# A change to a kernel

A Trainium2 kernel in Tile. Each change is traced through the code before it is run; then its result is given, and at the end why.

## The inputs

From the reference program:

~~~python
D_MODEL = 1024
BATCH = 1
SEQ = 256
DEPTH = 1
N_HEADS = 8
HEAD_DIM = D_MODEL // (2 * N_HEADS)
V_DIM = 2 * HEAD_DIM
ATT_QK_WIDTH = N_HEADS * 2 * HEAD_DIM
ATT_V_WIDTH = N_HEADS * V_DIM
ROPE_DIM = HEAD_DIM // 4
ROPE_THETA = 500000.0
Q_BLOCK = 128
POOL_WINDOWS = (2, 4, 8, 16)
N_POOL_GROUPS = 4
POOL_GROUP_IN = 128
POOL_WIDTH = N_POOL_GROUPS * POOL_GROUP_IN
POOL_GROUP_OUT = D_MODEL // N_POOL_GROUPS
N_BRANCHES = 2
D_FF = 4 * D_MODEL
IN_WIDTH = 2 * ATT_QK_WIDTH + ATT_V_WIDTH + POOL_WIDTH + N_BRANCHES * D_MODEL
RMS_EPS = 1e-6
MEM_LEN = 256
HEAD_DIM_2 = 64
NSA_HEADS = D_MODEL // 128
NSA_KV_HEADS = NSA_HEADS // 4
NSA_GROUP = NSA_HEADS // NSA_KV_HEADS
NSA_WIDTH = NSA_HEADS * HEAD_DIM_2
NSA_KV_WIDTH = NSA_KV_HEADS * HEAD_DIM_2
CMP_BLOCK = 32
CMP_STRIDE = 16
CMP_HIDDEN = 2 * HEAD_DIM_2
SLC_BLOCK = 64
N_SELECT = 8
WINDOW = 256
NSA_QBLOCK = SLC_BLOCK
GLA_HEADS = 4
GLA_DK = 64
GLA_DV = 128
GLA_KEY_WIDTH = GLA_HEADS * GLA_DK
GLA_GATE_RANK = 16
def setup_inputs(seed=0):
    out = dict(first_inputs(seed))
    for name, value in second_inputs(seed + 1).items():
        if name != "x":
            out[name + "_2"] = value
    return out
def setup_inputs(seed=0):
    import zlib
    import numpy as np
    out = dict(_drawn_inputs(seed))
    spreads = {}
    factors = {'lam_k1': 3.466,
     'lam_q2': 3.657,
     'subln_g': 5.096,
     'norm_mlp_g': 2.691,
     'ln_mix_g_2': 3.661,
     'nsa_gate_b_2': 5.892,
     'cmp_pos_k_2': 8.0,
     'gla_b_alpha_2': 3.26,
     'gla_norm_g_2': 8.0,
     'ln_x_g_2': 8.0,
     'ln_mem_g_2': 8.0,
     'ln_ffn_g_2': 13.692,
     'conv_b_2': 18.196,
     'ln_final_g_2': 7.948,
     'cmp_pos_v_2': 3.666}
    for name, (base, spread) in spreads.items():
        noise = np.random.default_rng([zlib.crc32(name.encode()), seed]).standard_normal(out[name].shape)
        drawn = base * np.exp(spread * noise) if base else spread * noise
        out[name] = __import__('jax').numpy.asarray(drawn.astype(out[name].dtype))
    for name, factor in factors.items():
        out[name] = (out[name] * factor).astype(out[name].dtype)
    return out
~~~

## The kernel

This version passes the check below. Parts that the changes do not touch are left out, as marked.

~~~python
import math
from contextlib import ExitStack, contextmanager
import numpy as np
import concourse.bass as bass
import concourse.tile as tile
from concourse import mybir
F32 = mybir.dt.float32
F32R = mybir.dt.float32r
I32 = mybir.dt.int32
AF = mybir.ActivationFunctionType
OP = mybir.AluOpType
AX = mybir.AxisListType
PSUM = bass.MemoryType.PSUM
P = 128
S = 256
D = 1024
NT = 2
EPS = 1e-6
NEG = -1e30
LAM_INIT = 0.8 - 0.6 * math.exp(-0.3 * 0)
CH = 1024
def constants():
# ... lines 23 to 41 left out
    same = (p[:, None] // 64) == (p[None, :] // 64)
# ... lines 43 to 63 left out
CONSTS = constants()
GROUPS = (("invf",), ("band",),
          ("alibi", "slopes", "qtab", "cmpbias0", "cmpbias1", "cmprow", "glatri", "tri16", "rem16", "chunk16", "sel", "blk"), ("causal",))
BLOBS = [np.concatenate([CONSTS[n] for n in g], 1) for g in GROUPS]
def body(tc, I, C, out, dbg=None):
    nc = tc.nc
    V, A, G, PE, SP = nc.vector, nc.scalar, nc.gpsimd, nc.tensor, nc.sync
    es = ExitStack()
    def pool(stack, name, bufs=1, **kw):
        return stack.enter_context(tc.tile_pool(name=name, bufs=bufs, **kw))
    def later(n):
        return tc.high_priority(offset=-n)
    def dump(name, ap):
        if dbg is not None and name in dbg:
            SP.dma_start(dbg[name], ap)
# ... lines 79 to 87 left out
    mmp = pool(es, "mm", 2, space=PSUM)
    tpp = pool(es, "tp", 2, space=PSUM)
    def bcast_dram(src, n, off=0):
        return bass.AP(tensor=src.tensor, offset=src.offset + off, ap=[[0, P], [1, n]])
    cst = {}
    def load_consts(gi, pl, eng):
        names, blob = GROUPS[gi], BLOBS[gi]
        t = pl.tile([P, blob.shape[1]], F32, name=f"cst{gi}")
        eng.dma_start(t, C[gi])
        o = 0
        for n in names:
            w = CONSTS[n].shape[1]
            cst[n] = t[:, o:o + w]
            o += w
    x = xp.tile([P, NT, D], F32, name="x")
    xsrc = I["x"][0].rearrange("(t p) d -> p t d", p=P)
    neghalf = consts.tile([P, 8], F32, name="neghalf")
    V.memset(neghalf, -0.5)
    ones = consts.tile([P, P], F32, name="ones")
    G.memset(ones, 1.0)
    warm = consts.tile([P, 8], F32, name="warm")
    A.activation(warm, neghalf, AF.Sin)
    gnames = ("norm_attn_g", "norm_mlp_g", "final_norm_g", "ln_mix_g_2", "ln_x_g_2", "ln_mem_g_2", "ln_ffn_g_2")
    def load_gain(t, nm, eng=A):
        src = I[nm] if len(I[nm].shape) == 2 else I[nm].rearrange("(o n) -> o n", o=1)
        eng.dma_start(t, src.rearrange("o (k p) -> (o k) p", p=P))
    gin0 = consts.tile([8, P], F32, name="gin0")
# ... lines 115 to 117 left out
    ident = consts.tile([P, P], F32, name="ident")
    G.affine_select(ident, ones, [[1, P]], OP.is_equal, 0.0, base=0, channel_multiplier=-1)
    def gain(src, n=D, eng=G):
        t = gbcp.tile([P, D], F32, name="gain")
        eng.dma_start(t[:, :n], bcast_dram(src, n))
        return t
    def gains_T(gin, n):
        tp = tpp.tile([P, 4, P], F32, name="tp")
        PE.transpose(tp[:, 0, 0:n], gin, ident[0:n, 0:n])
        g = consts.tile([P, n], F32, name=f"gT{n}")
        ins = V.tensor_copy(g, tp[:, 0, 0:n]).ins
        return g, ins
    gate = []
    def split(hi, lo, src, sub=V):
        ia = A.activation(hi, src, AF.Copy)
        iv = sub.tensor_tensor(lo, src, hi.bitcast(F32), op=OP.subtract)
        return ia.ins, iv.ins
    def wchunk_fine(w, nk, n):
        raw = rawp.tile([P, CH], F32, name="raw")
        hi = hip.tile([P, CH], F32R, name="whi")
        lo = lop.tile([P, CH], F32R, name="wlo")
        for k in range(nk):
            SP.dma_start(raw[:, k * n:(k + 1) * n], w[k * P:(k + 1) * P, :])
        def at(k):
            sl = slice(k * n, (k + 1) * n)
            return split(hi[:, sl], lo[:, sl], raw[:, sl], V)
        return (hi.rearrange("p (k n) -> p k n", n=n), lo.rearrange("p (k n) -> p k n", n=n)), at
    def wchunk(srcs, nk, n, made=None):
        raw = rawp.tile([P, CH], F32, name="raw")
# ... lines 147 to 154 left out
        hi = hip.tile([P, CH], F32R, name="whi")
        lo = lop.tile([P, CH], F32R, name="wlo")
        with behind(gate):
            ends = split(hi[:, :nk * n], lo[:, :nk * n], raw[:, :nk * n])
        if made is not None:
            made.append(ends)
        return (hi[:, :nk * n].rearrange("p (k n) -> p k n", n=n),
                lo[:, :nk * n].rearrange("p (k n) -> p k n", n=n))
    def mm3(ps, sh, sl, mh, ml, start, stop):
        PE.matmul(ps, sh, mh, start=start, stop=False)
        PE.matmul(ps, sh, ml, start=False, stop=False)
        PE.matmul(ps, sl, mh, start=False, stop=stop)
    def mm_both(ps, sh, sl, both, start, stop):
        if start:
            PE.matmul(ps, sh, both, start=True, stop=False)
        PE.matmul(ps[:, 1, :], sl, both[:, 0, :], start=False, stop=False)
        if not start:
            PE.matmul(ps, sh, both, start=False, stop=stop)
    def join(dst, ps, scale=None):
        j = junkp.tile([P, S], F32, name="half", bufs=2)
        A.activation(j, ps[:, 1, :], AF.Copy, scale=1.0 if scale is None else scale)
        if scale is None:
            V.tensor_tensor(dst, ps[:, 0, :], j, op=OP.add)
        else:
            V.scalar_tensor_tensor(dst, ps[:, 0, :], scale, j, op0=OP.mult, op1=OP.add)
    def act_pair(slot):
        both = acts.tile([P, 8, 2, S], F32R, name=f"act{slot}")
        return both[:, :, 0, :], both[:, :, 1, :], both
    def rstd_of(ss, n, dim, r=None):
        if r is None:
            r = small.tile([P, 8], F32, name="rstd")
        if dim == 1:
            G.tensor_scalar(r[:, :n], ss[:, :n], EPS, None, op0=OP.add)
        else:
            G.tensor_scalar(r[:, :n], ss[:, :n], 1.0 / dim, EPS, op0=OP.mult, op1=OP.add)
        G.tensor_tensor(r[:, :n], r[:, :n], neghalf[:, :n], op=OP.pow)
        return r
    def mean_sq(src):
        ss = small.tile([P, 8], F32, name="ss")
        j = junkp.tile([P, D], F32, name="junk")
        A.activation(j, src, AF.Square, scale=D ** -0.5, accum_out=ss[:, 0:1])
        return ss
    def keep(nm):
        return consts.tile([P, 1], F32, name=nm)
    def rstd_row(src, nm):
        return rstd_of(mean_sq(src), 1, 1, keep(nm))
    def scaled(r, c, nm):
        o = keep(nm)
        G.tensor_scalar(o, r, c, None, op0=OP.mult)
        return o
    @contextmanager
    def behind(inss):
        with ExitStack() as st:
            for i in inss or ():
                st.enter_context(tc.issue_after(i))
            yield
    def gain_prod(src, g, t, b):
        ps = tpp.tile([P, 4, P], F32, name="tp")
        for j in range(4):
            PE.transpose(ps[:, j, :], src[:, (4 * b + j) * P:(4 * b + j + 1) * P], ident)
        p = junkp.tile([P, 4, P], F32, name="prod", bufs=2)
        i = V.tensor_tensor(p, ps, g[:, 4 * b:4 * b + 4, None].to_broadcast([P, 4, P]), op=OP.mult)
        return p, i.ins
    def gain_split(p, hl, t, k):
        h, l = (a[:, k:k + 2, t * P:(t + 1) * P] for a in hl[:2])
        return split(h, l, p[:, k % 4:k % 4 + 2, :])
    def gain_T(src, g, hl, t, halves=(0, 1)):
        for b in halves:
            p, _ = gain_prod(src, g, t, b)
            for k in (4 * b, 4 * b + 2):
                ends = gain_split(p, hl, t, k)
        return ends
    def rows_bc(pl, rs):
        ps = tpp.tile([P, 4, P], F32, name="tp")
        for t in range(NT):
            dg = junkp.tile([P, P], F32, name="diag", bufs=2)
            V.tensor_scalar(dg, ident, rs[t], None, op0=OP.mult)
            PE.matmul(ps[:, t, :], ones, dg, start=True, stop=True)
        o = pl.tile([P, S], F32, name="rbc")
        A.activation(o, ps[:, 0:2, :].rearrange("p t c -> p (t c)"), AF.Copy)
        return o
    def split_T(src, kts, hi, lo, t, scale=None):
        for b in range(0, kts, 4):
            n = min(4, kts - b)
            ps = tpp.tile([P, 4, P], F32, name="tp")
            for j in range(n):
                PE.transpose(ps[:, j, :], src[:, (b + j) * P:(b + j + 1) * P], ident)
            h = hi[:, b:b + n, t * P:(t + 1) * P]
            l = lo[:, b:b + n, t * P:(t + 1) * P]
            A.activation(h, ps[:, :n, :], AF.Copy, scale=1.0 if scale is None else scale)
            if scale is None:
                V.tensor_tensor(l, ps[:, :n, :], h.bitcast(F32), op=OP.subtract)
            else:
                V.scalar_tensor_tensor(l, ps[:, :n, :], scale, h.bitcast(F32), op0=OP.mult, op1=OP.subtract)
    def linB(hl, kts, srcs, n, evac, by_token=False, pre=(), banks=None, pairs=False):
        h, l = hl[:2]
        per = max(1, CH // n)
        ch = list(pre)
        for k0 in range(len(ch) * per, kts, per):
            nk = min(per, kts - k0)
            rows = (lambda ap: ap[:, :, k0:k0 + nk, :]) if pairs else (lambda ap: ap[k0 * P:(k0 + nk) * P, :])
            ch.append((k0, nk, wchunk([(rows(ap), off) for ap, off in srcs], nk, n)))
        bp, bn = banks or (mmp, "mm")
        ps = [bp.tile([P, 512], F32, name=bn) for _ in range(NT)]
        if by_token:
            order = [(c, t) for t in range(NT) for c in ch]
        else:
            order = [(c, t) for c in ch for t in range(NT)]
        for (k0, nk, (wh, wl)), t in order:
            sl = slice(t * P, (t + 1) * P)
            for j in range(nk):
                k = k0 + j
                mm3(ps[t][:, :n], h[:, k, sl], l[:, k, sl], wh[:, j, :], wl[:, j, :], k == 0, k == kts - 1)
            if k0 + nk == kts:
                evac(t, ps[t])
    def linA(hl, kts, w, ev):
        both = hl[2]
        per = CH // 256
        ch = [wchunk([(w[k0 * P:(k0 + per) * P, :], 0)], per, 256) for k0 in range(0, kts, per)]
        for m in range(2):
            ps = mmp.tile([P, 2, S], F32, name="mm") if m == 0 else tpp.tile([P, 4, P], F32, name="tp").rearrange(
                "p (a b) c -> p a (b c)", a=2)
            for k in range(kts):
                sl = slice(m * P, (m + 1) * P)
                wh, wl = ch[k // per]
                j = k % per
                mm_both(ps, wh[:, j, sl], wl[:, j, sl], both[:, k], k == 0, k == kts - 1)
            ev(ps, m, True)
    def first_pair(hl, ws, evs, ends, rows):
        both = hl[2]
        per = CH // 256
        chs = [[], []]
        for k0 in range(0, 8, per):
            for w, ch in zip(ws, chs):
                if len(chs[0]) + len(chs[1]) == 3:
                    gate[:] = ends
                ch.append(wchunk([(w[k0 * P:(k0 + per) * P, :], 0)], per, 256))
        pss = [[(mmp, php)[i].tile([P, 512], F32, name=("mm", "ph")[i]).rearrange("p (a c) -> p a c", a=2) for _ in range(2)] for i in range(2)]
        for c in range(2):
            if c == 1 and rows is not None:
                rows()
            for ch, ps, ev in zip(chs, pss, evs):
                wh, wl = ch[c]
                for m in range(2):
                    sl = slice(m * P, (m + 1) * P)
                    for j in range(per):
                        k = c * per + j
                        mm_both(ps[m], wh[:, j, sl], wl[:, j, sl], both[:, k], k == 0, k == 7)
                    if c == 1:
                        ev(ps[m], m, False)
    def mm_out(acc, hl_of, wh, wl, j, t, start, stop):
        zh, zl = hl_of
        for n in range(2):
            sl = slice(n * 512, (n + 1) * 512)
            PE.matmul(acc[t, n], zh, wh[:, j, sl], start=start, stop=False)
            PE.matmul(acc[t, n], zh, wl[:, j, sl], start=False, stop=False)
        for n in range(2):
            sl = slice(n * 512, (n + 1) * 512)
            PE.matmul(acc[t, n], zl, wh[:, j, sl], start=False, stop=stop)
    def add_res(acc, t, n, r=None):
        xa = x[:, t, n * 512:(n + 1) * 512]
        if r is None:
            V.tensor_tensor(xa, acc[t, n], xa, op=OP.add)
        else:
            V.scalar_tensor_tensor(xa, acc[t, n], r, xa, op0=OP.mult, op1=OP.add)
    def accs(pl):
        return {(t, n): pl.tile([P, 512], F32, name="ph") for t in range(NT) for n in range(2)}
    def last_rows(acc, parts, t, add, after=None, first=False):
        for n in range(2):
            sl = slice(n * 512, (n + 1) * 512)
            for i, (zh, zl, wh, wl) in enumerate(parts):
                if n == 1 and after is not None and i == len(parts) - 1:
                    after(t, 0)
                mm3(acc[t, n], zh, zl, wh[:, 0, sl], wl[:, 0, sl], first and i == 0, i == len(parts) - 1)
            add(acc, t, n)
        if after is not None:
            return after(t, 1)
    def out_proj(hl, kts, w, accp, after, add=add_res):
        h, l = hl[:2]
        acc = accs(accp)
        ch = [wchunk([(w[k * P:(k + 1) * P, :], 0)], 1, D) for k in range(kts)]
        k0 = kts - 4
        for k in range(k0):
            for t in range(NT):
                sl = slice(t * P, (t + 1) * P)
                mm_out(acc, (h[:, k, sl], l[:, k, sl]), *ch[k], 0, t, k == 0, False)
        held = []
        for n in range(2):
            ns = slice(n * 512, (n + 1) * 512)
            for t in range(NT):
                sl = slice(t * P, (t + 1) * P)
                for k in range(k0, kts):
                    if k == kts - 1 and held:
                        after(*held.pop())
# ... lines 349 to 352 left out
        return after(*held.pop())
    w_in = I["w_in"][0]
    hT = act_pair("a")
    g0T, ins = gains_T(gin0, 8)
    wk0 = w_in[:, D:D + 512]
    pre, pre_split = wchunk_fine(wk0, 2, 512)
    pre = [(0, 2, pre)]
    SP.dma_start(x[:, 1, :], xsrc[:, 1, :])
    def more(k0):
        made = []
        pre.append((k0, 2, wchunk([(wk0[k0 * P:(k0 + 2) * P, :], 0)], 2, 512, made)))
        return made[0]
    last = {}
    def queue(f, *a):
        with behind(last.values()):
            ends = f(*a)
        last.update((i.engine, i) for i in ends)
    prods = {}
    def products(t, b):
        prods[t, b], i = gain_prod(x[:, t, :], g0T, t, b)
        return [i]
    def prod_split(t, k):
        return gain_split(prods[t, k // 4], hT, t, k)
    queue(lambda: [ins])
    queue(products, 0, 0)
    queue(products, 0, 1)
    queue(prod_split, 0, 0)
    queue(pre_split, 0)
    queue(prod_split, 0, 2)
    queue(pre_split, 1)
    queue(prod_split, 0, 4)
    queue(prod_split, 0, 6)
    queue(products, 1, 0)
    queue(products, 1, 1)
    queue(prod_split, 1, 0)
    queue(prod_split, 1, 2)
    queue(more, 2)
    queue(prod_split, 1, 4)
    queue(prod_split, 1, 6)
    queue(more, 4)
    queue(more, 6)
    ends = list(last.values())
    r1 = []
    for t in range(NT):
        with behind(ends):
            r1.append(rstd_row(x[:, t, :], f"r1_{t}"))
    r1h = [scaled(r1[t], 0.5, f"r1h_{t}") for t in range(NT)]
    r1q = [scaled(r1[t], 0.125, f"r1q_{t}") for t in range(NT)]
    with ExitStack() as ph:
        b1 = pool(ph, "b1")
# ... lines 403 to 405 left out
        be = ph.enter_context(ExitStack())
        b1e = pool(be, "b1e")
        pos = b1.tile([P, NT], I32, name="pos")
        G.dma_start(pos, I["positions"].rearrange("o (t p) -> p (o t)", p=P))
        load_consts(0, b1, G)
        with behind(ends):
            posf = b1.tile([P, NT], F32, name="posf")
            V.tensor_copy(posf, pos)
            ang = b1.tile([P, 2, NT, 8], F32, name="ang")
            turn = b1.tile([P, 2, NT, 8], F32, name="turn")
            turni = b1.tile([P, NT, 8], I32, name="turni")
# ... lines 417 to 433 left out
            cs = b1.tile([P, NT, 16], F32, name="cs")
            sn = b1.tile([P, NT, 16], F32, name="sn")
            A.activation(sn[:, :, 8:16], turn[:, 0], AF.Sin)
            sin = A.activation(cs[:, :, 0:8], turn[:, 1], AF.Sin).ins
            V.tensor_scalar(sn[:, :, 0:8], sn[:, :, 8:16], -1.0, None, op0=OP.mult)
            V.tensor_copy(cs[:, :, 8:16], cs[:, :, 0:8])
        qT = b1.tile([P, 8, S], F32, name="qT")
        kT = b1.tile([P, 8, S], F32, name="kT")
        vs = b1.tile([P, NT, D], F32, name="v")
        def rope(t, v):
            g = v.rearrange("p (g d) -> p g d", d=64)
            ta = b1r.tile([P, 8, 16], F32, name="ropea")
            tb = b1r.tile([P, 8, 16], F32, name="ropeb")
            G.tensor_tensor(ta, g[:, :, 0:16], cs[:, t, None, :].to_broadcast([P, 8, 16]), op=OP.mult)
            G.tensor_tensor(tb[:, :, 0:8], g[:, :, 8:16], sn[:, t, None, 0:8].to_broadcast([P, 8, 8]), op=OP.mult)
            G.tensor_tensor(tb[:, :, 8:16], g[:, :, 0:8], sn[:, t, None, 8:16].to_broadcast([P, 8, 8]), op=OP.mult)
            G.tensor_tensor(g[:, :, 0:16], ta, tb, op=OP.add)
        evacs = []
        def qk_half(dst, base, sc, half, pre=(), banks=None):
            def ev(t, ps):
                v = b1r.tile([P, 512], F32, name="qk")
                evacs.append(A.activation(v, ps, AF.Identity, scale=sc[t]).ins)
                rope(t, v)
                with later(60):
                    tp = tpp.tile([P, 4, P], F32, name="tp")
                    for j in range(4):
                        PE.transpose(tp[:, j, :], v[:, j * P:(j + 1) * P], ident)
                V.tensor_copy(dst[:, 4 * half:4 * half + 4, t * P:(t + 1) * P], tp)
            linB(hT, 8, [(w_in[:, base + 512 * half:base + 512 * half + 512], 0)], 512, ev, pre=pre, banks=banks)
        qk_half(kT, D, r1, 0, pre)
        qk_half(qT, 0, r1q, 0, banks=(php, "sc"))
        ups = b1e.tile([P, NT, 512], F32, name="ups")
        def ev(t, ps):
            A.activation(ups[:, t, :], ps, AF.Identity, scale=r1[t])
        linB(hT, 8, [(w_in[:, 3 * D:3 * D + 512], 0)], 512, ev)
        with behind(evacs[1:2]):
            load_consts(1, b1e, A)
            load_consts(3, b1, A)
        gin = b1.tile([48, P], F32, name="gin")
        for i, nm in enumerate(gnames[1:]):
            load_gain(gin[8 * i:8 * i + 8, :], nm, G)
        wpool = rawp.tile([P, CH], F32, name="raw")
# ... lines 476 to 478 left out
        dT = b1e.tile([P, 4, S], F32, name="dT")
        band = cst["band"].rearrange("p (g c) -> p g c", g=4)
        for gp in range(2):
            ps = tpp.tile([P, 4, P], F32, name="tp")
            pv = ps.rearrange("p (a b) c -> p a (b c)", a=2)
            for i in range(2):
                g = 2 * gp + i
                u0, u1 = (ups[:, t, g * P:(g + 1) * P] for t in range(NT))
                PE.matmul(pv[:, i, 0:P], u0, band[:, g, 0:P], start=True, stop=True)
                PE.matmul(pv[:, i, P:S], u1, band[:, g, P + 16:], start=True, stop=False)
                PE.matmul(pv[:, i, P:P + 16], u0, band[:, g, P:P + 16], start=False, stop=True)
            V.tensor_copy(dT[:, 2 * gp:2 * gp + 2, :], pv)
        mrg = b1.tile([P, NT, D], F32, name="mrg")
        for t in range(NT):
            for n in range(2):
                ps = tpp.tile([P, 4, P], F32, name="tp")
                pv = ps.rearrange("p (a b) c -> p a (b c)", a=2)
                for i in range(2):
                    PE.matmul(pv[:, i, :], dT[:, 2 * n + i, t * P:(t + 1) * P], wpv[:, 2 * n + i, :], start=True, stop=True)
                sl = slice(n * 512, (n + 1) * 512)
                V.scalar_tensor_tensor(mrg[:, t, sl], ps.rearrange("p a b -> p (a b)"), 0.5, psbc[:, sl],
                                       op0=OP.mult, op1=OP.mult)
        be.close()
        b1l = pool(ph, "b1l", 2)
        lamv = b1.tile([P, 4, 64], F32, name="lamv")
        for i, nme in enumerate(("lam_q1", "lam_k1", "lam_q2", "lam_k2")):
            G.dma_start(lamv[:, i, :], bcast_dram(I[nme], 64))
        with behind(ends + [sin]):
            lams = b1.tile([P, 4], F32, name="lams")
            lamj = b1.tile([P, 64], F32, name="lamj")
# ... lines 509 to 512 left out
            neglam = b1.tile([P, 1], F32, name="neglam")
            V.scalar_tensor_tensor(neglam, lams[:, 3:4], -LAM_INIT, lams[:, 2:3], op0=OP.add, op1=OP.subtract)
        subg = b1.tile([P, P], F32, name="subg")
        G.dma_start(subg, bcast_dram(I["subln_g"], P))
        V.tensor_scalar(subg, subg, 0.5 * (1.0 - LAM_INIT), None, op0=OP.mult)
        def v_half(half):
            def ev(t, ps):
                A.activation(vs[:, t, half * 512:(half + 1) * 512], ps, AF.Identity, scale=r1[t])
            linB(hT, 8, [(w_in[:, 2 * D + 512 * half:2 * D + 512 * half + 512], 0)], 512, ev)
        def gates(g, use):
            def ev(t, ps):
                th = b1l.tile([P, 512], F32, name="th", bufs=4)
                A.activation(th, ps, AF.Tanh, scale=r1h[t])
                use(t, th)
            c0 = 3 * D + 512 + 512 * g
            linB(hT, 8, [(w_in[:, c0:c0 + 512], 0)], 512, ev)
        def attn_unit(t, h0, nh, obank):
            W = (t + 1) * P
            bank = [php.tile([P, 512], F32, name="sc") for _ in range(2)]
            mask = cst["causal"][:, S - W:S]
            sp = b1l.tile([P, 2, nh, W], F32, name="sp")
            st = small.tile([P, 2, 8], F32, name="nmax")
            sm = small.tile([P, 2, 8], F32, name="psum")
            bvs = [b[:, :nh * W].rearrange("p (h w) -> p h w", w=W) for b in bank]
            for i in range(nh):
                for c in range(2):
                    PE.matmul(bvs[c][:, i, :], qT[c * 64:(c + 1) * 64, h0 + i, t * P:(t + 1) * P],
                              kT[c * 64:(c + 1) * 64, h0 + i, 0:W], start=True, stop=True)
            for c in range(2):
                bv = bvs[c]
# ... lines 543 to 547 left out
            rs = small.tile([P, 2, 8], F32, name="rsum")
            V.reciprocal(rs[:, :, :nh], sm[:, :, :nh])
            cf = small.tile([P, 8], F32, name="coef")
# ... lines 551 to 554 left out
            tp = tpp.tile([P, 4, P], F32, name="tp")
            for i in range(nh):
                for kt in range(t + 1):
                    PE.transpose(tp[:, i * (t + 1) + kt, :], sp[:, 0, i, kt * P:(kt + 1) * P], ident)
            wT = b1l.tile([P, 4, P], F32, name="wT")
            V.tensor_copy(wT, tp)
# ... lines 561 to 567 left out
        def attn_quad(t, q):
            ob = opp.tile([P, 4, P], F32, name="o")
# ... lines 570 to 573 left out
            ss = small.tile([P, 8], F32, name="ss")
            junk = b1l.tile([P, P], F32, name="junk")
# ... lines 576 to 580 left out
            a = b1l.tile([P, 4, P], F32, name="a", bufs=4)
# ... lines 582 to 601 left out
        gT, _ = gains_T(gin, 48)
# ... lines 603 to 607 left out
            def pooled(t, th):
                V.scalar_tensor_tensor(mrg[:, t, sl], th, 1.0, mrg[:, t, sl], op0=OP.add, op1=OP.mult)
            def attended(t, th):
                av = aq[t, q].rearrange("p h d -> p (h d)")
                V.scalar_tensor_tensor(av, th, 1.0, av, op0=OP.add, op1=OP.mult)
                V.tensor_add(mrg[:, t, sl], mrg[:, t, sl], av)
                split_T(mrg[:, t, sl], 4, mT[0][:, 4 * q:4 * q + 4], mT[1][:, 4 * q:4 * q + 4], t)
# ... lines 615 to 618 left out
    with ExitStack() as ph:
# ... lines 620 to 624 left out
        def after(t, b):
            ends = gain_T(x[:, t, :], gcol["norm_mlp_g"], h2, t, (b,))
            if b:
                with behind(ends):
                    r = rstd_row(x[:, t, :], f"r2_{t}")
                    sq = keep(f"r2sq_{t}")
                    G.tensor_tensor(sq, r, r, op=OP.mult)
                    r2.append(sq)
            return ends
        ends = out_proj(mT, 8, I["w_out"][0], php, after)
        dump("x1", x)
        w_up, w_down = I["w_up"][0], I["w_down"][0]
        NB = 16
        zs = {}
        def relu2(b):
            z = {}
            def ev(ps, m, whole):
                if not z:
                    z["r"] = zp.tile([P, 2, S], F32, name="relu")
                    zs[b] = [zp.tile([P, 2, S], F32R, name=nm) for nm in ("zh", "zl")]
                join(z["r"][:, m, :], ps)
                if whole and m == 0:
                    return
                ms = slice(0 if whole else m, m + 1)
                r = z["r"][:, ms]
                zh, zl = (a[:, ms] for a in zs[b])
                V.scalar_tensor_tensor(r, r, 0.0, r, op0=OP.max, op1=OP.mult)
                A.activation(zh, r, AF.Copy)
                V.tensor_tensor(zl, r, zh.bitcast(F32), op=OP.subtract)
            return ev
        def up_w(b):
            return w_up[:, b * 256:(b + 1) * 256]
        def down_w(b):
            return [wchunk([(w_down[b * 256 + j * P:b * 256 + (j + 1) * P, :], 0)], 1, D) for j in range(2)]
        def rows(b, ws, t):
            return [(zs[b][0][:, j, t * P:(t + 1) * P], zs[b][1][:, j, t * P:(t + 1) * P], *ws[j]) for j in range(2)]
        hT = act_pair("b")
        rr, rx = [], []
        def after(t, b):
# ... lines 664 to 670 left out
            sq = small.tile([P, 1], F32, name="rsq")
# ... lines 672 to 695 left out
    with ExitStack() as ph:
# ... lines 697 to 700 left out
        w1b = acts.tile([P, 2, 16, P], F32, name="acta")
# ... lines 702 to 705 left out
        kv1 = b2.tile([P, NT, 512], F32, name="kv1")
        def ev(t, ps):
            A.activation(kv1[:, t, :], ps, AF.Identity, scale=rr[t])
        linB(hT, 8, [(w2[:, 512:1024], 0)], 512, ev, by_token=True)
        qT = b2.tile([P, 4, S], F32, name="qT2")
        def ev(t, ps):
            qs = junkp.tile([P, 4, 2, 64], F32, name="prod", bufs=2)
            A.activation(qs.rearrange("p g k d -> p k g d"),
                         ps.rearrange("p (k g d) -> p k g d", k=2, g=4), AF.Identity, scale=rrq[t])
            tp = tpp.tile([P, 4, P], F32, name="tp")
            for g in range(4):
                PE.transpose(tp[:, g, :], qs[:, g].rearrange("p k d -> p (k d)"), ident)
            V.tensor_tensor(qT[:, :, t * P:(t + 1) * P], tp, cst["qtab"][:, :, None].to_broadcast([P, 4, P]), op=OP.mult)
        linB(hT, 8, [(w2[:, 0:512], 0)], 512, ev, banks=(php, "ph"))
        kv2 = b2.tile([P, NT, 296], F32, name="kv2")
        def ev(t, ps):
            A.activation(kv2[:, t, :], ps[:, :296], AF.Identity, scale=rr[t])
        linB(hT, 8, [(w2[:, 1024:1304], 0), (w2[:, 2840:2856], 280)], 296, ev)
        ksT = b2.tile([P, S], F32, name="ksT")
        kwT = b2.tile([P, S], F32, name="kwT")
        tp = tpp.tile([P, 4, P], F32, name="tp")
# ... lines 727 to 731 left out
        gb = b2.tile([P, 24], F32, name="gb")
        G.dma_start(gb, bcast_dram(I["nsa_gate_b_2"], 24))
        gt = b2.tile([P, NT, 24], F32, name="gt")
# ... lines 735 to 740 left out
        sps = php.tile([P, 2, 2, P], F32, name="ph")
# ... lines 742 to 748 left out
        posin = b2.tile([32, P], F32, name="posin")
        for a, nm in enumerate(("cmp_pos_k_2", "cmp_pos_v_2")):
            G.dma_start(posin[16 * a:16 * a + 16, :], I[nm][0].rearrange("(m r) d -> m (r d)", r=2))
        tp = tpp.tile([P, 4, P], F32, name="tp")
        PE.transpose(tp[:, 0, 0:32], posin, ident[0:32, 0:32])
        posT = b2.tile([P, 32], F32, name="posT")
        V.tensor_copy(posT, tp[:, 0, 0:32])
        hps = php.tile([P, P], F32, name="ph")
        cm = []
        for a in range(2):
            ab = []
            for half in range(2):
                c = b2r.tile([P, 8, 2, 16], F32, name=f"cmp{a}{half}", bufs=1)
# ... lines 762 to 777 left out
        hsb = b2.tile([P, P], F32, name="hsb")
        A.activation(hsb, hps, AF.Copy)
        tp = tpp.tile([P, 4, P], F32, name="tp")
        PE.transpose(tp[:, 0, :], hsb, ident)
        hz, hx, hy = (b2.tile([P, 64], F32, name=nm) for nm in ("hz", "hx", "hy"))
# ... lines 783 to 789 left out
        hd = b2.tile([P, 2, 2, 16], F32, name="hid")
# ... lines 791 to 794 left out
        w2c = b2.tile([P, 2, 64], F32, name="w2c")
        for a, nm in enumerate(("cmp_w2_k_2", "cmp_w2_v_2")):
            G.dma_start(w2c[:, a, :], I[nm][0])
        tp = tpp.tile([P, 4, P], F32, name="tp")
        for kvh in range(2):
            PE.matmul(tp[kvh * 64:(kvh + 1) * 64, 0, 0:16], w2c[:, 0, :], hid[0][:, kvh, :], start=True, stop=True)
        kcT = b2.tile([P, 2, 16], F32, name="kcT")
# ... lines 802 to 805 left out
        hrep = b2.tile([P, 2, 4, 16], F32, name="hrep")
        V.tensor_copy(hrep, hid[1][:, :, None, :].to_broadcast([P, 2, 4, 16]))
        tp = tpp.tile([P, 4, P], F32, name="tp")
        PE.matmul(tp[:, 0, 0:64], hrep.rearrange("p k g n -> p (k g n)"), w2c[:, 1, :], start=True, stop=True)
        vbd = b2.tile([P, 8, 64], F32, name="vbd")
        V.tensor_tensor(vbd, tp[:, 0, None, 0:64].to_broadcast([P, 8, 64]),
                        cst["blk"][:, :, None].to_broadcast([P, 8, 64]), op=OP.mult)
        pTs = b2.tile([P, 2, NT, 2, 4, P], F32, name="thm")
        def cmp_probs(t):
            s = b2r.tile([P, 8, 16], F32, name="cs_")
            bank = php.tile([P, 4, 2, 16], F32, name="ph")
# ... lines 817 to 821 left out
            mx = small.tile([P, 8], F32, name="cmx")
# ... lines 823 to 827 left out
            cf = small.tile([P, 8], F32, name="ccf")
# ... lines 829 to 831 left out
            tp = tpp.tile([P, 4, P], F32, name="tp")
            PE.transpose(tp[:, 0, :], s.rearrange("p h n -> p (h n)"), ident)
            pT = b2r.tile([P, P], F32, name="pcT")
            V.tensor_copy(pT, tp[:, 0, :])
            return pT
        def nsa_probs(t, br):
            W = (t + 1) * P
# ... lines 839 to 841 left out
            for g0 in range(0, 4, ng):
                banks = [php.tile([P, 512], F32, name="ph")[:, :ng * W].rearrange("p (h w) -> p h w", w=W)
# ... lines 844 to 849 left out
                sp = b2r.tile([P, 2, ng, W], F32, name="nsp")
                st = small.tile([P, 2, 4], F32, name="nmax2")
                sm = small.tile([P, 2, 4], F32, name="nsum")
# ... lines 853 to 864 left out
                cf = small.tile([P, 2, 4], F32, name="ncf")
# ... lines 866 to 872 left out
                for n, (kt, vg) in enumerate(groups):
                    tp = tpp.tile([P, 4, P], F32, name="tp")
# ... lines 875 to 885 left out
        brn = [b2.tile([P, 4, S], F32R, name=f"brn{p}") for p in "hl"]
        def nsa(t):
            ob = php.tile([P, 4, P], F32, name="ph")
# ... lines 889 to 902 left out
        pab = acts.tile([P, 2, 2, NT, 512], F32, name="acta")
        pa, pb = pab[:, 0], pab[:, 1]
        qkb, vb, rg = pa[:, 0], pa[:, 1], pb[:, 0]
        gng = b2.tile([P, P], F32, name="gng")
        G.dma_start(gng, bcast_dram(I["gla_norm_g_2"], P))
        V.tensor_scalar(gng, gng, 0.5, None, op0=OP.mult)
        def gla_proj():
            def ev(t, ps):
                A.activation(qkb[:, t, :], ps, AF.Identity, scale=rr[t])
            linB(hT, 8, [(w2[:, 1304:1816], 0)], 512, ev)
            def ev(t, ps):
                A.activation(vb[:, t, :], ps, AF.Identity, scale=rr[t])
            linB(hT, 8, [(w2[:, 1816:2328], 0)], 512, ev)
            def ev(t, ps):
                th = junkp.tile([P, 512], F32, name="prod", bufs=2)
                A.activation(th, ps, AF.Tanh, scale=rrh[t])
                V.scalar_tensor_tensor(rg[:, t, :], th, 1.0, ps, op0=OP.add, op1=OP.mult)
                rv = rg[:, t, :].rearrange("p (h e) -> p h e", h=4)
                V.scalar_tensor_tensor(rv, rv, rr[t], gng[:, None, :].to_broadcast([P, 4, P]), op0=OP.mult, op1=OP.mult)
            linB(hT, 8, [(w2[:, 2328:2840], 0)], 512, ev)
        og = pb[:, 1].rearrange("p t (h e) -> p t h e", h=4)
        def gla(bg):
            g1 = ExitStack()
            be = pool(g1, "bge")
            wa2 = be.tile([17, 256], F32, name="wa2")
            G.dma_start(wa2[0:16, :], I["gla_w_alpha2_2"][0])
            G.dma_start(wa2[16:17, :], I["gla_b_alpha_2"])
            alT = be.tile([17, NT, P], F32, name="alT")
            V.memset(alT, 1.0)
            tp = tpp.tile([P, 4, P], F32, name="tp")
# ... lines 933 to 935 left out
            ps = php.tile([P, NT, 256], F32, name="ph")
            for t in range(NT):
                PE.matmul(ps[:, t, :], alT[:, t, :], wa2, start=True, stop=True)
            la = be.tile([P, NT, 256], F32, name="la")
            lb = be.tile([P, NT, 256], F32, name="lb")
# ... lines 941 to 946 left out
            ks = bg.tile([P, NT, 256], F32, name="ks")
            dps = php.tile([P, 2, 4], F32, name="ph")
            dec = bg.tile([P, 2, 4], F32, name="dec")
            qdT = bg.tile([P, 2, S], F32, name="qdT")
            kdT = bg.tile([P, 2, S], F32, name="kdT")
            for t in range(NT):
                bp = php.tile([P, 2, 256], F32, name="ph")
                PE.matmul(bp[:, 0, :], cst["tri16"], la[:, t, :], start=True, stop=True)
                PE.matmul(bp[:, 1, :], cst["rem16"], la[:, t, :], start=True, stop=True)
                eb = be.tile([P, 2, 256], F32, name="eb")
                en = be.tile([P, 256], F32, name="en")
# ... lines 958 to 965 left out
                tp = tpp.tile([P, 4, P], F32, name="tp")
# ... lines 967 to 974 left out
            att = bl.tile([P, 2, 2, NT, P], F32, name="att")
            abanks = [php.tile([P, 2, NT, P], F32, name="ph") for _ in range(2)]
# ... lines 977 to 985 left out
            st = bl.tile([P, 3, 2, P], F32, name="st")
            for n in range(3):
                t, c = divmod(n, 2)
                rows = slice(c * 64, (c + 1) * 64)
                bank = php.tile([P, 2, P], F32, name="ph")
# ... lines 991 to 1001 left out
            banks = [[php.tile([P, 2, P], F32, name="ph") for _ in range(2)] for _ in range(NT)]
# ... lines 1003 to 1019 left out
            for t in range(NT):
                ss = small.tile([P, 8], F32, name="ss")
                for e in range(2):
                    junk = junkp.tile([P, P], F32, name="diag", bufs=2)
# ... lines 1024 to 1029 left out
        thm = b2.tile([P, NT, 2 * D], F32, name="thm")
        def merges(n):
            def ev(t, ps):
                A.activation(thm[:, t, n * 512:(n + 1) * 512], ps, AF.Tanh, scale=rrh[t])
            linB(hT, 8, [(w2[:, 2856 + 512 * n:2856 + 512 * n + 512], 0)], 512, ev)
# ... lines 1035 to 1044 left out
            def ev(t, ps):
                V.scalar_tensor_tensor(mix[:, t, sl], thm[:, t, sl], 1.0, ps, op0=OP.add, op1=OP.mult)
# ... lines 1047 to 1053 left out
        for n in range(2):
            sl = slice(n * 512, (n + 1) * 512)
            def ev(t, ps):
                tmp = junkp.tile([P, 512], F32, name="prod", bufs=2)
                V.scalar_tensor_tensor(tmp, thm[:, t, D + n * 512:D + (n + 1) * 512], 1.0, ps, op0=OP.add, op1=OP.mult)
                V.tensor_tensor(tmp, mix[:, t, sl], tmp, op=OP.add)
                split_T(tmp, 4, mixT[0][:, 4 * n:4 * n + 4], mixT[1][:, 4 * n:4 * n + 4], t, scale=0.5)
            linB(brg, 4, [(I["w_branch_gla_2"][0][:, sl], 0)], 512, ev, banks=((mmp, "mm"), (php, "ph"))[n])
    hx = act_pair("b")
    with ExitStack() as ph:
        b3 = pool(ph, "b3")
        b3r = pool(ph, "b3r", 4)
        mem = b3.tile([P, NT, D], F32, name="mem")
        SP.dma_start(mem, I["mem_2"][0].rearrange("(t p) d -> p t d", p=P))
        memb = b3.tile([P, 8, 2, S], F32R, name="memT")
# ... lines 1069 to 1073 left out
        def add_first(acc, t, n):
            xa = x[:, t, n * 512:(n + 1) * 512]
            V.scalar_tensor_tensor(xa, xa, rx[t], acc[t, n], op0=OP.mult, op1=OP.add)
        r3 = []
        def after(t, b):
            ends = gain_T(x[:, t, :], gcol["ln_x_g_2"], hx, t, (b,))
            if b:
                with behind(ends):
                    r3.append(rstd_row(x[:, t, :], f"r5_{t}"))
            return ends
        ends = out_proj(mixT, 8, I["w_out_2"][0], php, after, add_first)
        dump("x3", x)
        wkv = I["w_xkv_2"][0]
        kx = b3.tile([P, 4, S], F32, name="kx")
        vx = b3.tile([P, NT, 512], F32, name="vx")
        qx = b3.tile([P, 4, S], F32, name="qx")
        def k_part(i):
            def ev(ps, m, whole):
                join(kx[:, 2 * i + m, :], ps)
            linA(memT, 8, wkv[:, i * 256:(i + 1) * 256], ev)
        def q_part(i):
            def ev(ps, m, whole):
                join(qx[:, 2 * i + m, :], ps, 128 ** -0.5)
            linA(hx, 8, I["w_xq_2"][0][:, i * 256:(i + 1) * 256], ev)
        def v_part():
            def ev(t, ps):
                A.activation(vx[:, t, :], ps, AF.Copy)
            linB(memT, 8, [(wkv[:, 512:1024], 0)], 512, ev)
        def probs(t, hp):
            tk = slice(t * P, (t + 1) * P)
            bank = php.tile([P, 2, S], F32, name="ph")
            for i in range(2):
                PE.matmul(bank[:, i, :], qx[:, 2 * hp + i, tk], kx[:, 2 * hp + i, :], start=True, stop=True)
            st = small.tile([P, 8], F32, name="xmax")
            V.tensor_reduce(st[:, 0:2], bank, axis=AX.X, op=OP.max, negate=True)
            V.tensor_scalar(st[:, 0:2], st[:, 0:2], r3[t], None, op0=OP.mult)
            sp = b3r.tile([P, 2, S], F32, name="xsp")
            sm = small.tile([P, 8], F32, name="xsum")
# ... lines 1112 to 1116 left out
            with later(60):
                tp = tpp.tile([P, 4, P], F32, name="tp")
# ... lines 1119 to 1121 left out
            pT = b3r.tile([P, 4, P], F32, name="xpT")
# ... lines 1123 to 1125 left out
        def weighted(t, hp, pT):
            tk = slice(t * P, (t + 1) * P)
            ob = php.tile([P, 2, P], F32, name="ph")
            for i in range(2):
                h = 2 * hp + i
                for mt in range(2):
                    PE.matmul(ob[:, i, :], vx[:, mt, h * P:(h + 1) * P], pT[:, 2 * i + mt, :],
                              start=mt == 0, stop=mt == 1)
            hh = oxT[0][:, 2 * hp:2 * hp + 2, tk]
            A.activation(hh, ob, AF.Copy)
            V.tensor_tensor(oxT[1][:, 2 * hp:2 * hp + 2, tk], ob, hh.bitcast(F32), op=OP.subtract)
# ... lines 1137 to 1146 left out
    with ExitStack() as ph:
# ... lines 1148 to 1150 left out
        FF = 2816
        NM = FF // P
        NB = NM // 2
        cin = fp.tile([96, P], F32, name="cin")
# ... lines 1155 to 1159 left out
        def after(t, b):
            ends = gain_T(x[:, t, :], gcol["ln_ffn_g_2"], hf, t, (b,))
            if b:
                with behind(ends):
                    r6.append(rstd_row(x[:, t, :], f"r6_{t}"))
            return ends
        ends = out_proj(oxT, 4, I["w_xo_2"][0], php, after)
        dump("x4", x)
        tp = tpp.tile([P, 4, P], F32, name="tp")
        PE.transpose(tp[:, 0, 0:4 * NM], cin[0:4 * NM, :], ident[0:4 * NM, 0:4 * NM])
        cw = fp.tile([P, 4, NM], F32, name="cw")
        V.tensor_copy(cw, tp[:, 0, 0:4 * NM].rearrange("p (a m) -> p a m", m=NM))
        zs, bc = {}, []
        def gated(b):
            st = {}
            def ev_u(ps, m, whole):
                if "u" not in st:
                    st["u"] = zp.tile([P, 2, S], F32, name="u", bufs=2)
                    st["y"] = zp.tile([P, 2, S], F32, name="y")
# ... lines 1179 to 1196 left out
            def ev_g(ps, m, whole):
                if "g" not in st:
                    st["g"] = zp.tile([P, 2, S], F32, name="g", bufs=2)
                join(st["g"][:, m, :], ps)
                if b and m == 1:
                    product(st["g"], slice(0, 2))
            def product(g, ms):
                if b not in zs:
                    zs[b] = [zp.tile([P, 2, S], F32R, name=nm) for nm in ("zh2", "zl2")]
                y = st["y"][:, ms]
                zh, zl = (a[:, ms] for a in zs[b])
                V.tensor_tensor(y, y, g, op=OP.mult)
                A.activation(zh, y, AF.Copy)
                V.tensor_tensor(zl, y, zh.bitcast(F32), op=OP.subtract)
            return ev_u, ev_g
        def up_ws(b):
            return w_up[:, b * 256:(b + 1) * 256], w_up[:, FF + b * 256:FF + (b + 1) * 256]
        def rows(b, ws, t):
            return [(zs[b][0][:, j, t * P:(t + 1) * P], zs[b][1][:, j, t * P:(t + 1) * P], *ws[j]) for j in range(2)]
        osrc = out[0].rearrange("(t p) d -> p t d", p=P)
        def final_rows(b, w):
            sss = [small.tile([P, 8], F32, name="ss") for _ in range(NT)]
            xos = [zp.tile([P, D], F32, name="xo", bufs=2) for _ in range(NT)]
            tails = [mmp.tile([P, 512], F32, name="mm")[:, 0:256] for _ in range(2)]
            def piece(t, c0, c1, ps, parts, first):
                sl = slice(c0, c1)
                for i, (zh, zl, wh, wl) in enumerate(parts):
                    mm3(ps, zh, zl, wh[:, 0, sl], wl[:, 0, sl], first and i == 0, i == len(parts) - 1)
                return V.scalar_tensor_tensor(x[:, t, sl], ps, r6[t], x[:, t, sl], op0=OP.mult, op1=OP.add).ins
            def square(t, sl, n, eng):
                xa = x[:, t, sl]
                if eng is A:
                    jk = junkp.tile([P, D], F32, name="junk")
                    A.activation(jk[:, sl], xa, AF.Square, scale=D ** -0.5, accum_out=sss[t][:, n:n + 1])
                else:
                    V.scalar_tensor_tensor(xos[t][:, sl], xa, 1.0 / D, xa, op0=OP.mult, op1=OP.mult,
                                           accum_out=sss[t][:, n:n + 1])
            def gained(t, sl):
                V.tensor_tensor(xos[t][:, sl], x[:, t, sl], gfin[:, sl], op=OP.mult)
            def scale(t, n):
                s0 = sss[t][:, 0:1]
                i = V.scalar_tensor_tensor(s0, s0, EPS, sss[t][:, n:n + 1], op0=OP.add, op1=OP.add).ins
                G.tensor_tensor(s0, s0, neghalf[:, 0:1], op=OP.pow)
                return s0, i
# ... lines 1241 to 1286 left out
_INS = ["x", "positions", "norm_attn_g", "w_in", "lam_q1", "lam_k1", "lam_q2", "lam_k2", "subln_g", "w_pool",
# ... lines 1288 to 1292 left out
def kernel(**inputs):
# ... lines 1294 to 1297 left out
    for name in _INS:
        a = np.ascontiguousarray(inputs[name])
        arrays[f"in_{name}"] = a
        aps[name] = nc.dram_tensor(f"in_{name}", a.shape, mybir.dt.from_np(a.dtype), kind="ExternalInput").ap()
    cs = []
    for i, b in enumerate(BLOBS):
        arrays[f"const_{i}"] = b
        cs.append(nc.dram_tensor(f"const_{i}", b.shape, F32, kind="ExternalInput").ap())
    out = nc.dram_tensor("out", (1, S, D), F32, kind="ExternalOutput").ap()
# ... lines 1307 to 1311 left out
~~~

## The check

Each version is built for the chip and then run in the instruction-level simulator with its race detector on. The run must end, and the outputs must be finite and agree with the reference within bounds. A version can fail by a data race, a semaphore race, a deadlock, NaN or inf, wrong values, a read of memory that it has not written, or a refusal by the build. The simulator fills memory that was never written with NaN and refuses most reads of bytes that still belong to an earlier tile. Tile gives a tile its slot at its first write; tiles of one tag take their slots in the order in which the code first writes them, while other ready work may be reordered; a deadlock over slots is found when the kernel is built.

## Change 1, to the kernel above

~~~diff
--- before.py
+++ after.py
@@ -208,13 +208,13 @@
             for i in inss or ():
                 st.enter_context(tc.issue_after(i))
             yield
-    def gain_prod(src, g, t, b):
+    def gain_prod(src, g, t, b, pe=False):
         ps = tpp.tile([P, 4, P], F32, name="tp")
         for j in range(4):
-            PE.transpose(ps[:, j, :], src[:, (4 * b + j) * P:(4 * b + j + 1) * P], ident)
+            ip = PE.transpose(ps[:, j, :], src[:, (4 * b + j) * P:(4 * b + j + 1) * P], ident)
         p = junkp.tile([P, 4, P], F32, name="prod", bufs=2)
         i = V.tensor_tensor(p, ps, g[:, 4 * b:4 * b + 4, None].to_broadcast([P, 4, P]), op=OP.mult)
-        return p, i.ins
+        return (p, i.ins, ip.ins) if pe else (p, i.ins)
     def gain_split(p, hl, t, k):
         h, l = (a[:, k:k + 2, t * P:(t + 1) * P] for a in hl[:2])
         return split(h, l, p[:, k % 4:k % 4 + 2, :])
@@ -369,28 +369,52 @@
         last.update((i.engine, i) for i in ends)
     prods = {}
     def products(t, b):
-        prods[t, b], i = gain_prod(x[:, t, :], g0T, t, b)
-        return [i]
+        prods[t, b], *ends = gain_prod(x[:, t, :], g0T, t, b, True)
+        return ends
     def prod_split(t, k):
         return gain_split(prods[t, k // 4], hT, t, k)
+    first_ps = [mmp.tile([P, 512], F32, name="mm") for _ in range(NT)]
+    def warm_up(n):
+        for _ in range(n):
+            i = PE.matmul(first_ps[1][:, 0:P], ones, ones, start=True, stop=True)
+        return [i.ins]
+    def first_rows(t, k0, k1):
+        sl = slice(t * P, (t + 1) * P)
+        for k in range(k0, k1):
+            wh, wl = pre[k // 2][2]
+            j = k % 2
+            PE.matmul(first_ps[t], hT[0][:, k, sl], wh[:, j, :], start=k == 0, stop=False)
+            PE.matmul(first_ps[t], hT[0][:, k, sl], wl[:, j, :], start=False, stop=False)
+            i = PE.matmul(first_ps[t], hT[1][:, k, sl], wh[:, j, :], start=False, stop=k == 7)
+        return [i.ins]
     queue(lambda: [ins])
     queue(products, 0, 0)
     queue(products, 0, 1)
+    queue(warm_up, 9)
     queue(prod_split, 0, 0)
     queue(pre_split, 0)
+    queue(first_rows, 0, 0, 1)
     queue(prod_split, 0, 2)
     queue(pre_split, 1)
+    queue(products, 1, 0)
+    queue(first_rows, 0, 1, 2)
+    queue(prod_split, 1, 0)
+    queue(more, 2)
+    queue(first_rows, 1, 0, 2)
+    queue(prod_split, 1, 2)
+    queue(first_rows, 0, 2, 4)
     queue(prod_split, 0, 4)
     queue(prod_split, 0, 6)
-    queue(products, 1, 0)
     queue(products, 1, 1)
-    queue(prod_split, 1, 0)
-    queue(prod_split, 1, 2)
-    queue(more, 2)
+    queue(first_rows, 1, 2, 4)
+    queue(more, 4)
     queue(prod_split, 1, 4)
+    queue(first_rows, 0, 4, 6)
+    queue(first_rows, 1, 4, 6)
     queue(prod_split, 1, 6)
-    queue(more, 4)
     queue(more, 6)
+    queue(first_rows, 0, 6, 8)
+    queue(first_rows, 1, 6, 8)
     ends = list(last.values())
     r1 = []
     for t in range(NT):
@@ -449,7 +473,7 @@
             G.tensor_tensor(tb[:, :, 8:16], g[:, :, 0:8], sn[:, t, None, 8:16].to_broadcast([P, 8, 8]), op=OP.mult)
             G.tensor_tensor(g[:, :, 0:16], ta, tb, op=OP.add)
         evacs = []
-        def qk_half(dst, base, sc, half, pre=(), banks=None):
+        def qk_half(dst, base, sc, half, done=None, banks=None):
             def ev(t, ps):
                 v = b1r.tile([P, 512], F32, name="qk")
                 evacs.append(A.activation(v, ps, AF.Identity, scale=sc[t]).ins)
@@ -459,8 +483,12 @@
                     for j in range(4):
                         PE.transpose(tp[:, j, :], v[:, j * P:(j + 1) * P], ident)
                 V.tensor_copy(dst[:, 4 * half:4 * half + 4, t * P:(t + 1) * P], tp)
-            linB(hT, 8, [(w_in[:, base + 512 * half:base + 512 * half + 512], 0)], 512, ev, pre=pre, banks=banks)
-        qk_half(kT, D, r1, 0, pre)
+            if done:
+                for t in range(NT):
+                    ev(t, done[t])
+                return
+            linB(hT, 8, [(w_in[:, base + 512 * half:base + 512 * half + 512], 0)], 512, ev, banks=banks)
+        qk_half(kT, D, r1, 0, first_ps)
         qk_half(qT, 0, r1q, 0, banks=(php, "sc"))
         ups = b1e.tile([P, NT, 512], F32, name="ups")
         def ev(t, ps):
~~~

### Trace

1. The diff, hunk by hunk.
 - `gain_prod` gains `pe=False` and with True also returns the last transpose's instruction. It touches a "tp" bank and a "prod" slot.
 - `products` passes True and returns two ends, one on V and one on PE.
 - `first_ps` is two "mm" tiles `[P, 512]` F32 of 2048 bytes, one bank each. `warm_up` writes `first_ps[1][:, 0:P]`. `first_rows` reads `hT` and `pre` and writes `first_ps[t]`.
 - The queue list is reordered and interleaved with PE work.
 - `qk_half` drops `pre`, adds `done`, and calls `ev(t, done[t])` instead of `linB`.

2. Return shapes. `prods[t, b], *ends = gain_prod(..., True)` unpacks a 3-tuple into p and a list of two. The other printed caller, `p, _ = gain_prod(src, g, t, b)` in `gain_T`, keeps pe False and gets a pair. `last.update((i.engine, i) for i in ends)` now stores a PE entry. `queue` reads `last.values()` on entry to `behind`, before the update, so no view changes under iteration. This closes.

3. Is every operand of `first_rows` written earlier in the code? Trace in order:
 - (0,0,1): k=0, t=0. `hT` k=0,1 for t=0 comes from `prod_split(0, 0)`. The weight is `pre[0][2]`, j=0, bytes `hi[:, 0:512]`, written by `pre_split(0)`. Both precede.
 - (0,1,2): k=1, j=1, columns 512:1024, from `pre_split(1)`. Precedes.
 - (1,0,2): t=1 k=0,1 from `prod_split(1, 0)`, which reads `prods[1, 0]` from `products(1, 0)`. Precedes.
 - (0,2,4): `pre[1]` is appended by `more(2)`; `hT` by `prod_split(0, 2)`. Precedes.
 - (1,2,4): `prod_split(1, 2)`. Precedes.
 - (0,4,6): `pre[2]` from `more(4)`, `hT` from `prod_split(0, 4)`. Precedes.
 - (1,4,6): `prod_split(1, 4)`, reading `prods[1, 1]` from `products(1, 1)`. Precedes.
 - (0,6,8) and (1,6,8): `pre[3]` from `more(6)`, `hT` from `prod_split(0, 6)` and `prod_split(1, 6)`. Precedes.
 No index exceeds the list: at k=7, `k // 2` is 3, with four entries. Tile records each read after write, so PE waits on the A and V splits.

4. Can the "prod" ring of 2 jam under the new order? Slots: (0,0) takes one and (0,1) the other. `products(1, 0)` needs the slot of (0,0), whose readers are `prod_split(0, 0)` and `prod_split(0, 2)`; both now stand before it. `products(1, 1)` needs the slot of (1,0), read by `prod_split(1, 0)` and `prod_split(1, 2)`, or that of (0,1), read by `prod_split(0, 4)` and `prod_split(0, 6)`, all of them also before it. Had `products(1, 0)` been put ahead of `prod_split(0, 2)`, the NoSync edge on V would have opposed the slot release. The printed order avoids that.

5. Can the "tp" ring of 2 jam? The users are `gains_T`, then (0,0), (0,1), (1,0), (1,1). Tile (0,1) needs the gains tile released by its V copy, which is traced before. Tile (1,0) needs (0,0)'s V multiply, traced before; (1,1) needs (0,1)'s. PE holds these transposes behind `first_rows` calls, and each of those waits only on splits traced earlier. Neither V multiply depends on a later PE instruction. No cycle.

6. Do the PE edges make a cycle with ACT and V? Each edge leads from a later-traced instruction to an earlier one. Example: `products(1, 1)` transposes stand behind `first_rows(0, 2, 4)`, which needs `more(2)`, whose splits stand behind `prod_split(1, 0)`, which needs `products(1, 0)`, whose transposes stand behind `first_rows(0, 0, 1)`. The chain only goes backwards in the code. The slot counts of raw, whi and wlo are left out. Within this sequence, a reused weight slot would be chunk 0's or a later one's. With fewer than four slots, `more(6)` could need chunk 0 released; its readers are `first_rows` up to (1,0,2), all traced before `more(4)`. With two slots `more(4)` would need the same readers, and `more(6)` would need chunk 1's readers, ending at (1,2,4), also before. Closed for any count from two up.

7. The "mm" ring holds two banks, both taken by `first_ps`. The first write is to `first_ps[1]` in `warm_up`, the second to `first_ps[0]`; reversed creation order does not matter. Is a third "mm" tile written before `ev` releases them? The printed lines between have none: `qk_half(qT, ...)` uses `banks=(php, "sc")`. The next printed "mm" tiles are those of the `ups` linB, after `ev(0)` and `ev(1)` of kT.

8. Does `warm_up` spoil the accumulation? It issues nine matmuls of `ones` by `ones`, all F32 SBUF operands, `ones` filled by the GpSimd memset, 128 columns, `start=True`. Then `first_rows(1, 0, 2)` at k=0 issues `start=k == 0`, so True, over all 512 columns. The Trainium skill's page on PSUM says `first_mm` clears the written-bits of the whole 2 KiB bank and overwrites. The warm-up sums of 128 are thus lost. Could those matmuls land after the k=0 one? The TensorE page says matmuls start and complete in program order, and the overlapping write dependency plus the queue's NoSync edge fixes that program order.

9. Group flags. For t=0, k=0 has start and k=7's third matmul has stop; the calls split 0..8 as 0:1, 1:2, 2:4, 4:6, 6:8, each k once. For t=1: 0:2, 2:4, 4:6, 6:8, each k once. Does the other open group clear bits? The two groups and the transposes lie in different banks, so no `start` hits an open group's bank. The three products per k match `mm3`: hi·hi, hi·lo, lo·hi.

10. The evacuation. `ev(t, done[t])` reads `[P, 512]` by ACT from the bank, the shape `linB` handed over. Each `first_ps[t]` is complete in trace order before. ACT may read bank t=0 while PE still works on t=1; those are separate banks, so no collision. `r1` is made before `qk_half`, as needed for `sc[t]`.

11. Do parallel reads and writes in `hT` race? PE reading k=0,1 for t=0 meets ACT and V writing other k or other t columns, which are disjoint bytes. A coarser tracking would add waits towards earlier code only, which step 6 covers.

12. `ends` now carries a PE instruction. `behind(ends)` around the `rstd_row`, angle and lambda blocks orders PE instructions in them, if any, after `first_rows(1, 6, 8)`. Printed lines there use G, V and A. An added edge again points backwards. The later rebinding `hT = act_pair("b")` comes after the last call of `first_rows`.

13. Callers of `qk_half` in left-out lines cannot be checked; both printed calls fit the new signature. The riskiest new access is the warm-up write into `first_ps[1]`, closed by `start=k == 0` over the whole bank; next is the "prod" reuse by `products(1, 0)`, closed by its place after `prod_split(0, 2)`. No fault was found, so the forecast is that the version passes.

Verdict before the run: it passes the check (chance of passing: 91 in 100).

### Result

The version passed the check.

## Why change 1 passed

A near version deadlocked:

~~~text
DeadlockException: Deadlock detected!
Tile prod_171 (needed by I-172, InstTensorTensor from kernel.py::216) is waiting for a slot of tag 'prod' (without tag= or offset=, a tile's tag is its name) of pool 'junk' (bufs=2); all of that tag's slots are held by prod_126, prod_153.
Tile raw_343 (needed by I-344, InstDMACopy from kernel.py::154) is waiting for a slot of tag 'raw' (without tag= or offset=, a tile's tag is its name) of pool 'raw' (bufs=4); all of that tag's slots are held by raw_197, raw_219, raw_331, raw_337.
If the tiles on a line above must be live at the same time, raise bufs= for their tag or give some of them another tag.
[cut]
~~~

From that version to this one:

~~~diff
--- before.py
+++ after.py
@@ -401,15 +401,15 @@
     queue(prod_split, 1, 0)
     queue(more, 2)
-    queue(products, 1, 1)
     queue(first_rows, 1, 0, 2)
     queue(prod_split, 1, 2)
     queue(first_rows, 0, 2, 4)
     queue(prod_split, 0, 4)
+    queue(prod_split, 0, 6)
+    queue(products, 1, 1)
     queue(first_rows, 1, 2, 4)
+    queue(more, 4)
     queue(prod_split, 1, 4)
-    queue(more, 4)
     queue(first_rows, 0, 4, 6)
     queue(first_rows, 1, 4, 6)
-    queue(prod_split, 0, 6)
     queue(prod_split, 1, 6)
     queue(more, 6)
~~~

The easiest place to break is the second reuse of the "prod" ring, `bufs=2`. `products(1, 1)` needs the slot of product (1, 0), whose last reader is `prod_split(1, 2)`, or that of product (0, 1), whose last reader is `prod_split(0, 6)`. `queue` puts each call's V work behind the previous V end with `tc.issue_after`. So both readers of one of these products, `prod_split(1, 0)` and `prod_split(1, 2)` or `prod_split(0, 4)` and `prod_split(0, 6)`, must be queued before `queue(products, 1, 1)`, and here all four are.

The near version queued `products(1, 1)` ahead of `prod_split(1, 2)`, `prod_split(0, 4)` and `prod_split(0, 6)`. Its V multiply waited for a slot, while the splits that would free one were bound to issue after that multiply. The message shows this: prod_171 waits, with both slots held by prod_126 and prod_153, likely products (0, 1) and (1, 0). The raw_343 wait is likely a consequence, since raw tiles are freed by splits stuck behind the same V work. The rule comes from the message and from `bufs=2` with `issue_after`: a reused slot's readers must not be ordered behind its new writer.

Moving `more(4)` ahead of `prod_split(1, 4)` is not shown by any run to be needed.

The other new risk, the warm-up sums in `first_ps[1]`, is closed by `start=k == 0`, which overwrites all 512 columns, with matmuls completing in program order per the TensorE page.

On a chip. No chip run of this version is shown, and a pass in the simulator leaves that open.

The trace in hindsight. Step 4 decided it: it recounts the two slots and places the readers of products (1, 0) and (0, 1) before `products(1, 1)`, where the near version had the last reader of neither before it. The closing step ranks the warm-up write and the `products(1, 0)` reuse highest, whereas the near run failed at a slot reuse that is likely `products(1, 1)`. Step 6 reasoned over unseen slot counts for the weights; the message gives four for raw, while those of whi and wlo stay unprinted. The pass settles that no slot cycle is found and that the unseen `wchunk` lines do no harm here.

To carry over. When calls chained by `issue_after` are reordered, list for each reused slot of a small ring every reader of the old tile, and check that all of them are queued before the new tile's writer on the same engine.
